# Stick-breaking attention: causal mask moved from GpSimd gate multiplies to a TensorE bias matmul, with Vector step order and head-preparation steps rescheduled

A Trainium2 kernel in raw Bass, reviewed for correctness before it was run.

## The reference

~~~python
import jax
import jax.numpy as jnp
from jax import lax
import numpy as np
D_MODEL = 1024
BATCH = 1
SEQ = 2048
DEPTH = 1
CHUNK = 64
MEM_LEN = 256
EPS = 1e-6
SB_HEAD_DIM = 64
SB_WIDTH = D_MODEL // 2
SB_HEADS = SB_WIDTH // SB_HEAD_DIM
SB_BLOCK = 128
LRU_WIDTH = D_MODEL // 4
LRU_BLOCKS = 4
LRU_BLOCK_DIM = LRU_WIDTH // LRU_BLOCKS
LRU_CONV = 4
LRU_C = 8.0
LRU_A_MIN = 0.9
LRU_A_MAX = 0.999
SG_WIDTH = D_MODEL // 4
SG_GROUPS = 4
SG_GROUP_DIM = SG_WIDTH // SG_GROUPS
SG_CHUNK = 128
MIX_WIDTH = SB_WIDTH + LRU_WIDTH + SG_WIDTH
IN_WIDTH = 3 * SB_WIDTH + 2 * LRU_WIDTH + 2 * SG_WIDTH
XA_HEADS = 4
XA_HEAD_DIM = D_MODEL // XA_HEADS
D_FF = ((8 * D_MODEL // 3 + 127) // 128) * 128
FFN_CONV = 3
kernel_name = 'hybrid_sb_rglru_sgmlp_block'
def _rms(x):
    xf = x.astype(jnp.float32)
    return xf * lax.rsqrt(jnp.mean(xf * xf, axis=-1, keepdims=True) + EPS)
def rmsnorm(x, g):
    return (_rms(x) * g.astype(jnp.float32)).astype(x.dtype)
def causal_dwconv(x, w, b):
    k, c = w.shape
    y = lax.conv_general_dilated(x, w[:, None, :].astype(x.dtype), window_strides=(1,), padding=[(k - 1, 0)], dimension_numbers=('NWC', 'WIO', 'NWC'), feature_group_count=c)
    return y + b.astype(x.dtype)
def stick_breaking_attention(q, k, v):
    seq = q.shape[2]
    scale = q.shape[-1] ** -0.5
    outs = []
    for blk in range(seq // SB_BLOCK):
        q0 = blk * SB_BLOCK
        q1 = q0 + SB_BLOCK
        z = jnp.einsum('bhqd,bhkd->bhqk', q[:, :, q0:q1], k[:, :, :q1]).astype(jnp.float32) * scale
        t_idx = q0 + jnp.arange(SB_BLOCK)[:, None]
        s_idx = jnp.arange(q1)[None, :]
        mask = s_idx < t_idx
        log_stay = jnp.where(mask, jax.nn.log_sigmoid(-z), 0.0)
        tail = lax.cumsum(log_stay, axis=3, reverse=True) - log_stay
        w = jnp.where(mask, jnp.exp(jax.nn.log_sigmoid(z) + tail), 0.0)
        outs.append(jnp.einsum('bhqk,bhkd->bhqd', w.astype(v.dtype), v[:, :, :q1]))
    return jnp.concatenate(outs, axis=2)
def rg_lru(x, w_a, b_a, w_x, b_x, lam):
    bsz, seq, c = x.shape
    xf = x.astype(jnp.float32)
    xb = xf.reshape(bsz, seq, LRU_BLOCKS, LRU_BLOCK_DIM)
    r = jax.nn.sigmoid(jnp.einsum('bsnc,ncd->bsnd', xb, w_a.astype(jnp.float32)).reshape(bsz, seq, c) + b_a.astype(jnp.float32))
    i = jax.nn.sigmoid(jnp.einsum('bsnc,ncd->bsnd', xb, w_x.astype(jnp.float32)).reshape(bsz, seq, c) + b_x.astype(jnp.float32))
    log_a = -LRU_C * r * jax.nn.softplus(-lam.astype(jnp.float32))
    a = jnp.exp(log_a)
    u = jnp.sqrt(-jnp.expm1(2.0 * log_a)) * (i * xf)
    def combine(left, right):
        a_l, h_l = left
        a_r, h_r = right
        return a_l * a_r, a_r * h_l + h_r
    _, h = lax.associative_scan(combine, (a, u), axis=1)
    return h.astype(x.dtype)
def spatial_gating(u, v, g_v, w_s, b_s):
    bsz, seq, c = v.shape
    v = rmsnorm(v, g_v)
    vc = v.reshape(bsz, seq // SG_CHUNK, SG_CHUNK, SG_GROUPS, SG_GROUP_DIM)
    pos = jnp.arange(SG_CHUNK)
    mask = (pos[None, :] // CHUNK) <= (pos[:, None] // CHUNK)
    w = jnp.where(mask[None], w_s, 0.0).astype(v.dtype)
    mixed = jnp.einsum('gij,bnjgc->bnigc', w, vc) + jnp.transpose(b_s)[None, None, :, :, None].astype(v.dtype)
    return u * mixed.reshape(bsz, seq, c)
def hybrid_mixer(h, w_in, lru_conv_w, lru_conv_b, lru_w_a, lru_b_a, lru_w_x, lru_b_x, lru_lambda, sg_norm, sg_w, sg_b, mix_norm, w_out):
    bsz, seq, _ = h.shape
    p = h @ w_in
    cuts = np.cumsum([SB_WIDTH, SB_WIDTH, SB_WIDTH, LRU_WIDTH, LRU_WIDTH, SG_WIDTH]).tolist()
    q, k, v, xr, yg, su, sv = jnp.split(p, cuts, axis=-1)
    def heads(t):
        return t.reshape(bsz, seq, SB_HEADS, SB_HEAD_DIM).transpose(0, 2, 1, 3)
    a_out = stick_breaking_attention(heads(q), heads(k), heads(v)).transpose(0, 2, 1, 3).reshape(bsz, seq, SB_WIDTH)
    b_out = rg_lru(causal_dwconv(xr, lru_conv_w, lru_conv_b), lru_w_a, lru_b_a, lru_w_x, lru_b_x, lru_lambda) * jax.nn.gelu(yg)
    c_out = spatial_gating(jax.nn.gelu(su), jax.nn.gelu(sv), sg_norm, sg_w, sg_b)
    mixed = jnp.concatenate([_rms(a_out), _rms(b_out), _rms(c_out)], axis=-1) * mix_norm.astype(jnp.float32)
    return mixed.astype(h.dtype) @ w_out
def memory_cross_attention(h, mem_n, w_q, w_kv, w_o):
    bsz, seq, _ = h.shape
    q = (h @ w_q).reshape(bsz, seq, XA_HEADS, XA_HEAD_DIM)
    k, v = jnp.split(mem_n @ w_kv, 2, axis=-1)
    k = k.reshape(bsz, -1, XA_HEADS, XA_HEAD_DIM)
    v = v.reshape(bsz, -1, XA_HEADS, XA_HEAD_DIM)
    s = jnp.einsum('bshd,bmhd->bhsm', q, k).astype(jnp.float32) * (XA_HEAD_DIM ** -0.5)
    pr = jax.nn.softmax(s, axis=-1).astype(v.dtype)
    o = jnp.einsum('bhsm,bmhd->bshd', pr, v).reshape(bsz, seq, D_MODEL)
    return o @ w_o
def conv_gated_ffn(h, w_up, conv_w, conv_b, w_down):
    z = causal_dwconv(h @ w_up, conv_w, conv_b)
    g, up = jnp.split(z, 2, axis=-1)
    return (jax.nn.gelu(g) * up) @ w_down
def setup_inputs(seed: int = 0) -> dict:
    key = jax.random.key(seed)
    ks = jax.random.split(key, 32)
    L = DEPTH
    def normal(i, shape, scale):
        return scale * jax.random.normal(ks[i], shape, jnp.float32)
    def gain(i, n):
        return 1.0 + 0.05 * jax.random.normal(ks[i], (L, n), jnp.float32)
    a0 = jax.random.uniform(ks[10], (L, LRU_WIDTH), jnp.float32, LRU_A_MIN, LRU_A_MAX)
    s = a0 ** (1.0 / LRU_C)
    lam = jnp.log(s) - jnp.log1p(-s)
    return {
        'x': normal(0, (BATCH, SEQ, D_MODEL), 1.0),
        'mem': normal(1, (BATCH, MEM_LEN, D_MODEL), 1.0),
        'norm_mix_pre': gain(2, D_MODEL),
        'w_in': normal(3, (L, D_MODEL, IN_WIDTH), D_MODEL ** -0.5),
        'lru_conv_w': normal(4, (L, LRU_CONV, LRU_WIDTH), LRU_CONV ** -0.5),
        'lru_conv_b': normal(5, (L, LRU_WIDTH), 0.1),
        'lru_w_a': normal(6, (L, LRU_BLOCKS, LRU_BLOCK_DIM, LRU_BLOCK_DIM), LRU_BLOCK_DIM ** -0.5),
        'lru_b_a': normal(7, (L, LRU_WIDTH), 0.1),
        'lru_w_x': normal(8, (L, LRU_BLOCKS, LRU_BLOCK_DIM, LRU_BLOCK_DIM), LRU_BLOCK_DIM ** -0.5),
        'lru_b_x': normal(9, (L, LRU_WIDTH), 0.1),
        'lru_lambda': lam,
        'sg_norm': gain(11, SG_WIDTH),
        'sg_w': normal(12, (L, SG_GROUPS, SG_CHUNK, SG_CHUNK), 0.5 * SG_CHUNK ** -0.5),
        'sg_b': 1.0 + normal(13, (L, SG_GROUPS, SG_CHUNK), 0.1),
        'mix_norm': gain(14, MIX_WIDTH),
        'w_out': normal(15, (L, MIX_WIDTH, D_MODEL), MIX_WIDTH ** -0.5),
        'norm_mix_post': gain(16, D_MODEL),
        'norm_xa_pre': gain(17, D_MODEL),
        'norm_mem': gain(18, D_MODEL),
        'xa_w_q': normal(19, (L, D_MODEL, D_MODEL), D_MODEL ** -0.5),
        'xa_w_kv': normal(20, (L, D_MODEL, 2 * D_MODEL), D_MODEL ** -0.5),
        'xa_w_o': normal(21, (L, D_MODEL, D_MODEL), D_MODEL ** -0.5),
        'norm_xa_post': gain(22, D_MODEL),
        'norm_ffn_pre': gain(23, D_MODEL),
        'ffn_w_up': normal(24, (L, D_MODEL, 2 * D_FF), D_MODEL ** -0.5),
        'ffn_conv_w': normal(25, (L, FFN_CONV, 2 * D_FF), FFN_CONV ** -0.5),
        'ffn_conv_b': normal(26, (L, 2 * D_FF), 0.1),
        'ffn_w_down': normal(27, (L, D_FF, D_MODEL), D_FF ** -0.5),
        'norm_ffn_post': gain(28, D_MODEL),
    }
def reference(x, mem, norm_mix_pre, w_in, lru_conv_w, lru_conv_b, lru_w_a, lru_b_a, lru_w_x, lru_b_x, lru_lambda, sg_norm, sg_w, sg_b, mix_norm, w_out, norm_mix_post, norm_xa_pre, norm_mem, xa_w_q, xa_w_kv, xa_w_o, norm_xa_post, norm_ffn_pre, ffn_w_up, ffn_conv_w, ffn_conv_b, ffn_w_down, norm_ffn_post):
    for l in range(DEPTH):
        h = rmsnorm(x, norm_mix_pre[l])
        y = hybrid_mixer(h, w_in[l], lru_conv_w[l], lru_conv_b[l], lru_w_a[l], lru_b_a[l], lru_w_x[l], lru_b_x[l], lru_lambda[l], sg_norm[l], sg_w[l], sg_b[l], mix_norm[l], w_out[l])
        x = x + rmsnorm(y, norm_mix_post[l])
        h = rmsnorm(x, norm_xa_pre[l])
        y = memory_cross_attention(h, rmsnorm(mem, norm_mem[l]), xa_w_q[l], xa_w_kv[l], xa_w_o[l])
        x = x + rmsnorm(y, norm_xa_post[l])
        h = rmsnorm(x, norm_ffn_pre[l])
        y = conv_gated_ffn(h, ffn_w_up[l], ffn_conv_w[l], ffn_conv_b[l], ffn_w_down[l])
        x = x + rmsnorm(y, norm_ffn_post[l])
    return x
_drawn_inputs = setup_inputs
def setup_inputs(seed=0):
    import zlib
    import numpy as np
    out = dict(_drawn_inputs(seed))
    spreads = {}
    factors = {'lru_b_a': 6.159, 'lru_b_x': 3.965, 'sg_norm': 7.075}
    for name, (base, spread) in spreads.items():
        noise = np.random.default_rng([zlib.crc32(name.encode()), seed]).standard_normal(out[name].shape)
        drawn = base * np.exp(spread * noise) if base else spread * noise
        out[name] = jnp.asarray(drawn.astype(out[name].dtype))
    for name, factor in factors.items():
        out[name] = (out[name] * factor).astype(out[name].dtype)
    return out
~~~

## The kernel before

This version passed the check below.

Parts that the change does not touch are left out, as marked.

~~~python
import concourse.bass as bass
from concourse import mybir
from contextlib import ExitStack
F32 = mybir.dt.float32
F32R = mybir.dt.float32r
ACT = mybir.ActivationFunctionType
ALU = mybir.AluOpType
AX = mybir.AxisListType
P = 128
BANK = 512
SEQ, D = 2048, 1024
KD = D // P
TT = SEQ // P
NB = SEQ // BANK
TPB = BANK // P
MEM = 256
EPS = 1e-6
HEADS, HD = 8, 64
SBW = HEADS * HD
LRU, SG = 256, 256
LT = LRU // P
CONV = 4
LRU_C = 8.0
SGG, SGD = 4, 64
CHUNK = 64
COL_Q, COL_K, COL_V, COL_XR, COL_YG, COL_SU = 0, 512, 1024, 1536, 1792, 2048
XH, XHD = 4, 256
XK = XHD // P
MT = MEM // P
DFF = 2816
FT = DFF // P
FCONV = 3
ONE, ONE_DMA = 1, 16
class Space:
    SMALL = 640
# ... lines 36 to 48 left out
    def sb(self, name, shape, dt=F32, side=None):
# ... lines 50 to 59 left out
        return self.ctx.enter_context(self.nc.sbuf_tensor(f"{self.stage}_{name}", shape, dt, side=side))
    def sem(self, name):
        self.sems.append(self.nc.alloc_semaphore(f"{self.stage}_{name}"))
# ... lines 63 to 74 left out
def split_products(nc, out, terms, start, stop):
# ... lines 76 to 80 left out
    return last
def pairs(eng, n, body):
    if n > 2:
        with eng.Fori(0, n // 2 - 1) as i:
            body(i, False)
    body(n // 2 - 1, True)
def norm_transpose(nc, PS, ident, within, stage, src, gain, hi, lo, tokens, room=None, own=None):
    width = min(BANK // 2, tokens)
    groups, tiles = tokens // width, width // P
    N = groups * tiles
    OWN = min(N, 4) if room is None or room.shape[1] <= N else 0
    AHEAD = 2
    with Space(nc, stage, within) as S:
# ... lines 94 to 100 left out
        RING = len(x)
# ... lines 102 to 151 left out
        def _(dve):
            nc.vector.memset(eps[:, :], EPS).then_inc(eps_set, 1)
            def normalize(n):
                dve.wait_ge(rooted, n + 1)
                nc.vector.reciprocal(rt[:, n:n + 1], rt[:, n:n + 1]).then_inc(inverted, 1)
                dve.wait_ge(inverted, n + 1)
                nc.vector.tensor_scalar(x[n % RING], x[n % RING], rt[:, n:n + 1], None, ALU.mult).then_inc(normed, 1)
            for t in range(min(N, AHEAD * tiles)):
                normalize(t)
# ... lines 161 to 184 left out
def weight_units(nc, PS, within, stage, hi, lo, tokens, units, out, res, ready, raw=None):
    width = min(BANK, tokens)
    nb = tokens // width
    with Space(nc, stage, within) as S:
# ... lines 189 to 231 left out
        def _(act):
            def split(u, s, first):
                act.wait_ge(raw_in[s], u * 8 + (16 - 8 * s))
                if not first:
                    act.wait_ge(summed, nb * (u - 1))
                nc.scalar.activation(whi[:, s], raw[:, s], ACT.Copy).then_inc(hi_ready, 1)
            def read_out(u, s, first):
                if not first:
                    act.wait_ge(stored[s], u * 8 - 8 * s)
                for b in range(half):
                    act.wait_ge(summed, nb * u + b + 1)
                    nc.scalar.activation(res[:, s, b * width:(b + 1) * width], PS[:, banks(s) + b, 0:width],
                                         ACT.Copy).then_inc(act_out, 1)
            split(0, 0, True)
            def body(i, last):
# ... lines 247 to 310 left out
def token_units(nc, PS, within, stage, hi, lo, tokens, W, col, step, out, ready=(), room=None, room_ready=None):
    tiles = tokens // P
    with Space(nc, stage, within) as S:
# ... lines 314 to 349 left out
        def _(act):
            if room is not None:
                act.wait_ge(*room_ready[1])
            with act.Fori(0, 2) as u:
                for k in range(KD):
# ... lines 355 to 357 left out
                    else:
                        act.wait_ge(summed, u * tiles + ONE)
                    nc.scalar.activation(whi[:, k], raw[:, k % 2], ACT.Copy).then_inc(hi_ready, 1)
        @block.vector
        def _(dve):
# ... lines 363 to 376 left out
            for t in range(tiles):
                read_out(1, t)
        @block.tensor
        def _(pe):
            for sem, count in ready:
                pe.wait_ge(sem, count)
            with pe.Fori(0, 2) as u:
                for t in range(tiles):
                    bank = PS[:, t % 8]
                    part = slice(t * P, (t + 1) * P)
                    if t >= 8:
                        pe.wait_ge(copied, u * tiles + t - 7 + ONE)
                    else:
                        pe.wait_ge(copied, u * max(tiles + t - 7, t + 1) + ONE)
                    for k in range(KD):
                        if t == 0:
                            pe.wait_ge(w_ready, u * KD + k + 1 + ONE)
                        last = split_products(nc, bank, [(hi[:, k, part], lo[:, k, part], whi[:, k], wlo[:, k])],
                                              k == 0, k == KD - 1)
                        if t == tiles - 1 and k < KD - 1:
                            last.then_inc(used, 1)
                    last.then_inc(summed, 1)
def stick_breaking(nc, PS, ident, qk, v, out):
    groups = list(range(NB - 1, -1, -1))
    chunks = [(q, c, r, min(TPB, TPB * q + r + 1 - TPB * c)) for q in groups for c in range(q, -1, -1)
              for r in range(TPB)]
    blocks = [(q, c, TPB * c + j) for q in groups for c in range(q, -1, -1) for j in range(TPB)]
    STEPS = len(chunks)
    GROUPS = len(groups)
    ends = [max(k for k, b in enumerate(blocks) if b[0] == q) for q in groups]
    LAG = 8
    CR = 5
    WR = 4
    VR = 4
    ZB = 4
    TB = 2
    OB = 2
    LATE = 2
    SCALE = HD ** -0.5
    with Space(nc, "sb") as S:
        qraw, kraw = S.sb("qraw", [P, SEQ]), S.sb("kraw", [P, SEQ])
        vraw = S.sb("vraw", [P, TT, HD])
        qs = S.sb("qs", [P, 2, SEQ], F32R)
        kh = S.sb("kh", [P, 2, SEQ], F32R)
        kl = S.sb("kl", [HD, 2, SEQ], F32R)
        vs = S.sb("vs", [P, 2, TT, 2 * HD], F32R)
        gates = S.sb("gates", [P, CR, 2, BANK])
        take, leave = gates[:, :, 0], gates[:, :, 1]
        stick = S.sb("stick", [P, TPB, SEQ + 1])
        w = S.sb("w", [P, WR, TPB, BANK])
        whi = S.sb("whi", [P, VR, BANK], F32R)
        wlo = S.sb("wlo", [P, VR, BANK], F32R)
        refill = S.sb("refill", [P, BANK])
        zero = S.sb("zero", [P, BANK])
        before = S.sb("before", [P, 2, P])
        olo = S.sb("olo", [HD, BANK])
        res = S.sb("res", [HD, 2, BANK])
        q_in, k_in, v_in, ticks = S.sem("q_in"), S.sem("k_in"), S.sem("v_in"), S.sem("ticks")
        set_up, mask_set = S.sem("set_up"), S.sem("mask_set")
        hi_cast, split_done = S.sem("hi_cast"), S.sem("split_done")
        z_ready, gates_ready, masked = S.sem("z_ready"), S.sem("gates_ready"), S.sem("masked")
        scanned, weighed = S.sem("scanned"), S.sem("weighed")
        turned, hi_ready, lo_ready, applied = S.sem("turned"), S.sem("hi_ready"), S.sem("lo_ready"), S.sem("applied")
        olo_ready, res_ready = S.sem("olo_ready"), S.sem("res_ready")
        stored = [S.sem("stored0"), S.sem("stored1")]
        block = S.block()
        def w_slot(hs, k):
            return (hs * STEPS + k) // TPB % WR
        def columns(b):
            q, c, j = blocks[b]
            return max(0, j - TPB * q) * P
        def steps(i, last, chunk, turn, finish, prepare=None, at=()):
            for hs in range(2):
                h = 2 * i + hs
                for k in range(STEPS):
                    ahead = k + LAG
                    if ahead < STEPS:
                        chunk(h, hs, ahead)
                    elif not (last and hs == 1):
                        chunk(h + 1, 1 - hs, ahead - STEPS)
                    turn(h, hs, k)
                    if k - FINISH in ends:
                        finish(h, ends.index(k - FINISH))
                    if k == FINISH - 1 and hs == 1:
                        finish(h - 1, GROUPS - 1)
                    if prepare and k in at and not (last and hs == 1):
                        prepare(h + 1, 1 - hs, at.index(k))
                if hs == 1:
                    finish(h, GROUPS - 1)
        FINISH = 4
        @block.sync
        def _(sp):
            def load(h):
                for half in range(2):
                    rows = slice(half * HD, (half + 1) * HD)
                    sp.dma_start(qraw[rows, :], qk[bass.ds(h * HD, HD), :]).then_inc(q_in, 16)
                    sp.dma_start(kraw[rows, :], qk[bass.ds(h * HD + SBW, HD), :]).then_inc(k_in, 16)
                sp.dma_start(vraw[:, :, :], v[:, bass.ds(h * HD, HD)].rearrange("(t p) d -> p t d", p=P))\
                  .then_inc(v_in, 16)
# ... lines 476 to 485 left out
            load(0)
            pairs(sp, HEADS, body)
            for s in range(2):
                sp.wait_ge(stored[s], 16 * HEADS * GROUPS // 2 + ONE_DMA)
        @block.scalar
        def _(act):
            def prepare(h, hs, part):
                if part == 0:
                    act.wait_ge(q_in, 32 * h + 32)
                    nc.scalar.activation(qs[:, hs], qraw[:, :], ACT.Copy).then_inc(hi_cast, 1)
                elif part == 1:
                    act.wait_ge(k_in, 32 * h + 32)
                    nc.scalar.activation(kh[:, hs], kraw[:, :], ACT.Copy).then_inc(hi_cast, 1)
                else:
                    act.wait_ge(v_in, 16 * h + 16)
                    nc.scalar.activation(vs[:, hs, :, 0:HD], vraw[:, :, :], ACT.Copy).then_inc(hi_cast, 1)
            def chunk(h, hs, k):
                q, c, r, n = chunks[k]
                g = h * STEPS + k
                act.wait_ge(z_ready, g + 1)
                act.wait_ge(weighed, g + 1)
                z = PS[:, k % ZB, 0:n * P]
                nc.scalar.activation(leave[:, k % CR, 0:n * P], z, ACT.Sigmoid, scale=-SCALE)
                nc.scalar.activation(take[:, k % CR, 0:n * P], z, ACT.Sigmoid, scale=SCALE).then_inc(gates_ready, 1)
            def cast(h, hs, k):
                b = h * STEPS + k
                c0 = columns(k)
                act.wait_ge(turned, b + 1 + WR * TPB)
                act.wait_ge(applied, b + 1)
                nc.scalar.activation(whi[:, k % VR, c0:BANK], PS[:, ZB + k % TB, c0:BANK], ACT.Copy)\
                  .then_inc(hi_ready, 1)
            def finish(h, n):
                act.wait_ge(applied, VR + h * STEPS + ends[n] + 1)
                act.wait_ge(res_ready, h * GROUPS + n + OB)
                nc.scalar.activation(olo[:, :], PS[HD:P, ZB + TB + n % 2], ACT.Copy).then_inc(olo_ready, 1)
            for part in range(3):
                prepare(0, 0, part)
            for k in range(LAG):
                chunk(0, 0, k)
            pairs(act, HEADS, lambda i, last: steps(i, last, chunk, cast, finish, prepare, (6, 9, 12)))
        @block.vector
        def _(dve):
            nc.vector.memset(zero[:, :], 0.0)
            nc.vector.memset(stick[:, :, :], 1.0).then_inc(set_up, 1)
            dve.wait_ge(set_up, 1)
            def split(h, hs, part):
                dve.wait_ge(hi_cast, 3 * h + part + 1)
                to, raw, hi = [(qs[HD:P, hs], qraw[HD:P, :], qs[HD:P, hs]), (kl[:, hs], kraw[0:HD, :], kh[0:HD, hs]),
                               (vs[:, hs, :, HD:2 * HD], vraw[:, :, :], vs[:, hs, :, 0:HD])][part]
                nc.vector.tensor_tensor(to, raw, f32(hi), ALU.subtract).then_inc(split_done, 1)
            def scan(h, hs, k):
                q, c, r, n = chunks[k]
                g = h * STEPS + k
                if c == q:
                    dve.wait_ge(masked, h * TT + (NB - 1 - q) * TPB + r + 1)
                    dve.wait_ge(weighed, g + CR - (TPB - 1))
                else:
                    dve.wait_ge(gates_ready, g + 1 + ZB)
                    dve.wait_ge(scanned, g - (TPB - 1))
                a, b = c * BANK, c * BANK + n * P
                rev = slice(n * P - 1, None, -1)
                plus = refill[:, BANK - n * P:BANK][:, rev] if c == q else zero[:, 0:n * P]
                nc.vector.tensor_tensor_scan(stick[:, r, a:b][:, rev], leave[:, k % CR, 0:n * P][:, rev], plus,
                                             1.0 if c == q else stick[:, r, b:b + 1], ALU.mult, ALU.add)\
                  .then_inc(scanned, 1)
            def remainder(h, hs, k):
                c0 = columns(k)
                dve.wait_ge(hi_ready, h * STEPS + k + 1)
                nc.vector.tensor_tensor(wlo[:, k % VR, c0:BANK], PS[:, ZB + k % TB, c0:BANK],
                                        f32(whi[:, k % VR, c0:BANK]), ALU.subtract).then_inc(lo_ready, 1)
            def finish(h, n):
                dve.wait_ge(olo_ready, h * GROUPS + n + 1)
                dve.wait_ge(stored[n % 2], h * 32 + 16 * (n // 2) + ONE_DMA)
                nc.vector.tensor_tensor(res[:, n % 2], PS[0:HD, ZB + TB + n % 2], olo[:, :], ALU.add)\
                  .then_inc(res_ready, 1)
            for part in range(3):
                split(0, 0, part)
            dve.wait_ge(mask_set, 2)
            for k in range(LAG):
                scan(0, 0, k)
            pairs(dve, HEADS, lambda i, last: steps(i, last, scan, remainder, finish, split, (7, 10, 13)))
        @block.gpsimd
        def _(pool):
            nc.gpsimd.memset(before[:, :, :], 1.0)
            nc.gpsimd.memset(refill[:, :], 0.0).then_inc(mask_set, 1)
            pool.wait_ge(mask_set, 1)
            nc.gpsimd.affine_select(out=before[:, :, :], in_=before[:, :, :], pattern=[[0, 2], [-1, P]],
                                    compare_op=ALU.is_gt, fill=0.0, base=0, channel_multiplier=1)
            nc.gpsimd.affine_select(out=refill[:, BANK - P:], in_=refill[:, BANK - P:], pattern=[[-1, P]],
                                    compare_op=ALU.is_gt, fill=1.0, base=0, channel_multiplier=1)\
              .then_inc(mask_set, 1)
            pool.wait_ge(mask_set, 2)
            pool.sem_inc(weighed, CR)
            pool.sem_inc(turned, WR * TPB)
            pool.sem_inc(applied, VR)
            pool.sem_inc(gates_ready, ZB)
            pool.sem_inc(lo_ready, TB)
            pool.sem_inc(res_ready, OB)
            for s in range(2):
                pool.sem_inc(stored[s], ONE_DMA)
            def mask(h, k):
                q, c, r, n = chunks[k]
                if c < q:
                    return
                pool.wait_ge(gates_ready, h * STEPS + k + 1 + ZB)
                part = slice((n - 1) * P, n * P)
                nc.gpsimd.tensor_tensor(gates[:, k % CR, :, part], gates[:, k % CR, :, part], before[:, :, :], ALU.mult)\
                  .then_inc(masked, 1)
            def weigh(h, hs, k):
                q, c, r, n = chunks[k]
                g = h * STEPS + k
                pool.wait_ge(scanned, g + 1)
                a = c * BANK
                if r == 0:
                    pool.wait_ge(turned, g + TPB)
                nc.gpsimd.tensor_tensor(w[:, w_slot(hs, k), r, 0:n * P], take[:, k % CR, 0:n * P],
                                        stick[:, r, a + 1:a + n * P + 1], ALU.mult).then_inc(weighed, 1)
            with pool.Fori(0, HEADS // 2) as i:
                for hs in range(2):
                    for k in range(STEPS):
                        mask(2 * i + hs, k)
                        if k:
                            weigh(2 * i + hs, hs, k - 1)
                        elif hs:
                            weigh(2 * i, 0, STEPS - 1)
                weigh(2 * i + 1, 1, STEPS - 1)
        @block.tensor
        def _(pe):
            def chunk(h, hs, k):
                q, c, r, n = chunks[k]
                if k == 0:
                    pe.wait_ge(split_done, 3 * h + 2)
                pe.wait_ge(gates_ready, h * STEPS + k + 1)
                z = PS[:, k % ZB, 0:n * P]
                t = slice((TPB * q + r) * P, (TPB * q + r + 1) * P)
                keys = slice(c * BANK, c * BANK + n * P)
                nc.tensor.matmul(z, qs[:, hs, t], kh[:, hs, keys], start=True, stop=False)
                nc.tensor.matmul(z, qs[0:HD, hs, t], kl[:, hs, keys], start=False, stop=True).then_inc(z_ready, 1)
            def apply(h, hs, k):
                q, c, j = blocks[k]
                n = groups.index(q)
                c0 = columns(k)
                first, last = (k == 0 or k - 1 in ends), k in ends
                if first:
                    pe.wait_ge(res_ready, h * GROUPS + n + 1)
                if k == 0:
                    pe.wait_ge(split_done, 3 * h + 3)
                pe.wait_ge(lo_ready, h * STEPS + k + 1 + TB)
                bank = PS[:, ZB + TB + n % 2, c0:BANK]
                if not last:
                    nc.tensor.matmul(bank, vs[:, hs, j, :], whi[:, k % VR, c0:BANK], start=first, stop=False)
                done = nc.tensor.matmul(bank[0:HD], vs[:, hs, j, 0:HD], wlo[:, k % VR, c0:BANK], start=False, stop=False)
                if last:
                    done = nc.tensor.matmul(bank, vs[:, hs, j, :], whi[:, k % VR, c0:BANK], start=False, stop=True)
                done.then_inc(applied, 1)
            waiting = []
            def turn(h, hs, k):
                q, c, j = blocks[k]
                if k % TPB == 0:
                    pe.wait_ge(weighed, CR + h * STEPS + k + TPB)
                pe.wait_ge(lo_ready, h * STEPS + k + 1)
                for r in range(columns(k) // P, TPB):
                    done = nc.tensor.transpose(PS[:, ZB + k % TB, r * P:(r + 1) * P],
                                               w[:, w_slot(hs, k), r, (j - TPB * c) * P:(j - TPB * c + 1) * P], ident[:, :])
                done.then_inc(turned, 1)
                waiting.append((h, hs, k))
                if len(waiting) > LATE:
                    apply(*waiting.pop(0))
            def body(i, last):
                steps(i, last, chunk, turn, lambda h, n: None)
                while waiting:
                    apply(*waiting.pop(0))
            for k in range(LAG):
                chunk(0, 0, k)
            pairs(pe, HEADS, body)
def project_resident(nc, PS, stage, actT, W, post, residual, out, gain=None):
    TB = 2
    WB = TB * P
    BLOCKS = SEQ // WB
    SEGS = [(0, SBW // P), (SBW // P, LT), (SBW // P + LT, LT)]
    with Space(nc, stage) as S:
        wraw = S.sb("wraw", [P, 2, D])
        whi, wlo = S.sb("whi", [P, KD, D], F32R), S.sb("wlo", [P, KD, D], F32R)
        a = S.sb("a", [P, 2, KD, WB])
        ahi, alo = S.sb("ahi", [P, 2, KD, WB], F32R), S.sb("alo", [P, 2, KD, WB], F32R)
        xres, y = S.sb("xres", [P, 2, TB, D]), S.sb("y", [P, 2, TB, D])
        junk, gB = S.sb("junk", [P, D]), S.sb("gB", [P, D])
        ss, rt, eps = S.sb("ss", [P, 2, TB]), S.sb("rt", [P, 2, TB]), S.sb("eps", [P, 1])
        w_in = [S.sem("w_in0"), S.sem("w_in1")]
        a_in, x_in, stored = ([S.sem(f"{n}{s}") for s in range(2)] for n in ("a_in", "x_in", "stored"))
        g_in, set_up, ticks = S.sem("g_in"), S.sem("set_up"), S.sem("ticks")
# ... lines 677 to 687 left out
        SETS = 1 if gain is None else 3
        block = S.block()
        def steps(eng, stages):
            def body(i, last):
                for s in range(2):
                    for what, ahead in stages:
                        if not last or s + ahead < 2:
                            what(2 * i + s + ahead, (s + ahead) % 2)
            pairs(eng, BLOCKS, body)
        def tile_banks(t):
            return PS[:, 2 * t:2 * t + 2].rearrange("p b n -> p (b n)")
# ... lines 699 to 730 left out
        def _(act):
# ... lines 732 to 741 left out
            def a_cast(b, s, first=False):
# ... lines 743 to 746 left out
                if not first:
                    act.wait_ge(summed, TB * b - TB)
                nc.scalar.activation(ahi[:, s], a[:, s], ACT.Copy).then_inc(a_hi, 1)
            def w_cast(k):
                act.wait_ge(w_in[k % 2], 16 * (k // 2) + 16)
# ... lines 752 to 784 left out
        def _(dve):
# ... lines 786 to 803 left out
            def norm_tiles(b, s):
                for t in range(TB):
# ... lines 806 to 811 left out
                    nc.vector.scalar_tensor_tensor(out=y[:, s, t], in0=tile_banks(t), scalar=rt[:, s, t:t + 1],
                                                   in1=gB[:, :], op0=ALU.mult, op1=ALU.mult).then_inc(freed, 1)
            if gain is not None:
                dve.wait_ge(gT_in, 16)
# ... lines 816 to 828 left out
        def _(pool):
            def pair_up(b, s, first=False):
                pool.wait_ge(a_squared, b + 1)
                if not first:
                    pool.wait_ge(averaged, b)
                nc.gpsimd.tensor_tensor(pair[:, :, :], sq[:, 0::2], sq[:, 1::2], ALU.add).then_inc(paired, 1)
            def normalize(b, s):
                pool.wait_ge(a_inverted, b + 1)
# ... lines 837 to 840 left out
            def add(b, s):
                pool.wait_ge(x_in[s], 8 * b + 16 - 8 * s)
                for t in range(TB):
                    pool.wait_ge(freed, TB * b + t + 1 + TB)
                    nc.gpsimd.tensor_tensor(y[:, s, t], y[:, s, t], xres[:, s, t], ALU.add).then_inc(finished, 1)
            pool.sem_inc(squared, ONE)
            for s in range(2):
# ... lines 848 to 898 left out
def project_after(nc, PS, within, stage, actT, W, K, post, residual, out, xres, y, sq_gB, whi, wlo, sq_gB_free,
                  y_free_at, banks_read, act_stored):
    with Space(nc, stage, within) as S:
# ... lines 902 to 916 left out
        RING = 2
        LEAD = 4
# ... lines 919 to 947 left out
        def lead_load(sp, k):
            sp.wait_ge(*act_stored(k + 1))
            load(sp, 0, k)
            if k == 1:
                for ahead in range(2, LEAD):
                    sp.wait_ge(lo_ready, ahead - 1 + RING)
                    load(sp, 0, ahead)
        def cast(act, k):
            s = k % 2
            nc.scalar.activation(whi[:, s], wraw[:, s], ACT.Copy)
            nc.scalar.activation(ahi[:, s], araw[:, s], ACT.Copy).then_inc(hi_ready, 1)
        def lead_hi(act, k):
            act.wait_ge(w_in[k], 32)
# ... lines 961 to 968 left out
        def add():
# ... lines 970 to 1000 left out
            def _(act):
# ... lines 1002 to 1009 left out
                def evacuate(g, t):
                    act.wait_ge(summed, g * TPB + t + 1 + ONE)
                    act.wait_ge(y_free, g * TPB + t + 1)
                    nc.scalar.activation(y[:, t, 0:BANK], PS[:, 2 * t], ACT.Copy).then_inc(act_freed, 1)
                def root(g, t):
                    act.wait_ge(act_freed, g * TPB + t + 1 + TPB)
# ... lines 1016 to 1025 left out
            def _(dve):
# ... lines 1027 to 1034 left out
                def norm(g, t):
# ... lines 1036 to 1039 left out
                    nc.vector.scalar_tensor_tensor(out=y[:, t], in0=y[:, t], scalar=rt[:, t:t + 1], in1=gB,
                                                   op0=ALU.mult, op1=ALU.mult).then_inc(y_ready, 1)
                    dve.wait_ge(x_in[t], g * 16 + 16)
                    dve.wait_ge(y_ready, n + 1 + TPB)
# ... lines 1044 to 1071 left out
def ffn_up(nc, PS, within, stage, hi, lo, W, conv_w, conv_b, out, c, ready, follow):
    HALO = FCONV - 1
    with Space(nc, stage, within) as S:
# ... lines 1075 to 1086 left out
        U = 2 * FT
# ... lines 1088 to 1122 left out
        def _(act):
            def split(i, s, first):
                act.wait_ge(raw_in[s], 16 * i + 16)
                if not first:
                    act.wait_ge(summed, NB * (2 * i + s - 1))
                nc.scalar.activation(whi[:, s], raw[:, s], ACT.Copy).then_inc(hi_ready, 1)
            def copy(i, s):
                act.wait_ge(taps, 6 * i + 3 * s + ONE)
# ... lines 1131 to 1156 left out
        def _(dve):
# ... lines 1158 to 1161 left out
            def conv(i, s):
# ... lines 1163 to 1168 left out
                nc.vector.tensor_scalar(c[:, s], z[:, s, HALO:HALO + SEQ], cw[:, HALO, s, bass.ds(i, 1)],
                                        cb[:, s, bass.ds(i, 1)], ALU.mult, ALU.add).then_inc(taps, 1)
                for j in range(HALO):
                    dve.wait_ge(taps, n + j + 1 + ONE)
                    nc.vector.scalar_tensor_tensor(out=c[:, s], in0=z[:, s, j:j + SEQ], scalar=cw[:, j, s, bass.ds(i, 1)],
                                                   in1=c[:, s], op0=ALU.mult, op1=ALU.add).then_inc(taps, 1)
            def body(i, last):
                conv(i, 0)
# ... lines 1177 to 1185 left out
                dve.wait_ge(taps, 6 * i + 6 + ONE)
                nc.vector.tensor_tensor(c[:, 1], c[:, 1], c[:, 0], ALU.mult).then_inc(done, 1)
            split(0, 0)
            split(0, 1)
# ... lines 1190 to 1210 left out
def cross_attention(nc, PS, ident, qT_d, kT_d, v_d, out):
    SCALE = XHD ** -0.5
    N = XH * NB
    with Space(nc, "xa") as S:
# ... lines 1215 to 1232 left out
        TURNED, OUT = 4, 6
        def scores(s):
            return PS[:, 2 * s:2 * s + 2].rearrange("p b (t m) -> p (b t) m", m=MEM)
        def steps(eng, stages):
            def body(b, last):
                for h in range(XH):
# ... lines 1239 to 1281 left out
        def _(act):
            def q_cast(n, h, first=False):
                s = h % 2
                act.wait_ge(q_in[s], 8 * n + 16 - 8 * s)
                if not first:
                    act.wait_ge(scored, n - 1)
                nc.scalar.activation(qh[:, s], qraw[:, s], ACT.Copy).then_inc(cast, 1)
            def exponent(n, h, first=False):
                s = h % 2
# ... lines 1291 to 1296 left out
            def p_cast(n, h, first=False):
# ... lines 1298 to 1300 left out
                for m in range(MT):
                    act.wait_ge(turned, n * MT + m + 1)
                    nc.scalar.activation(ph[:, s, m], PS[:, TURNED + m], ACT.Copy).then_inc(p_hi, 1)
            def read_out(n, h):
                act.wait_ge(res_free, n + 1)
                for d in range(XK):
                    act.wait_ge(summed, n * XK + d + 1 + ONE)
                    nc.scalar.activation(res[:, h % 2, d], PS[:, OUT + d], ACT.Copy).then_inc(copied, 1)
            act.wait_ge(k_in, 16)
            nc.scalar.activation(kh[:, :, :], kraw[:, :, :], ACT.Copy).then_inc(kv_cast, 1)
            q_cast(0, 0, True)
            q_cast(1, 1, True)
            act.wait_ge(v_in, 32)
            nc.scalar.activation(vh[:, :, :], vraw[:, :, :], ACT.Copy).then_inc(kv_cast, 1)
            exponent(0, 0, True)
            q_cast(2, 2)
# ... lines 1317 to 1320 left out
        def _(dve):
            def q_rest(n, h):
                s = h % 2
                dve.wait_ge(cast, n + 1)
                nc.vector.tensor_tensor(ql[:, s], qraw[:, s], f32(qh[:, s]), ALU.subtract).then_inc(split, 1)
            def softmax(n, h):
# ... lines 1327 to 1329 left out
                dve.wait_ge(peaked, n * 2 + 1)
                nc.vector.tensor_scalar(peak[:, s], peak[:, s], -SCALE, None, ALU.mult).then_inc(peaked, 1)
                dve.wait_ge(raised, (n + 1) * TPB)
                nc.vector.reciprocal(total[:, s], total[:, s]).then_inc(inverted, 1)
# ... lines 1334 to 1354 left out
        def _(pe):
            def score(n, h, first=False):
# ... lines 1357 to 1365 left out
                last.then_inc(scored, 1)
            def turn(n, h, first=False):
                pe.wait_ge(scaled, (n + 1) * TPB)
                if not first:
# ... lines 1370 to 1391 left out
def rg_lru(nc, PS, within, meanwhile, r_gi, proj, conv_w, conv_b, w_a, b_a, w_x, b_x, lam, out):
    HALO = CONV - 1
    with Space(nc, "rg", within) as S:
# ... lines 1395 to 1407 left out
        NBL = P // SGD
# ... lines 1409 to 1423 left out
        def _(pool):
            nc.gpsimd.memset(wa[:, :, :], 0.0)
            nc.gpsimd.memset(wx[:, :, :], 0.0).then_inc(zeroed, 1)
            pool.dma_start(x[:, :, HALO:], proj[0:LRU, :].rearrange("(m p) t -> p m t", p=P)).then_inc(x_in, 16)
        def linked(dve, ins):
# ... lines 1429 to 1478 left out
        def _(act):
            act.wait_ge(c_in, 16 * 8)
            n = 0
            for m in range(LT):
                for dst, bias in ((r, ba), (gi, bx)):
                    for b in range(NB):
                        n += 1
                        act.wait_ge(summed, n)
                        nc.scalar.activation(dst[:, m, b * BANK:(b + 1) * BANK], PS[:, (n - 1) % 8], ACT.Sigmoid,
                                             bias=bias[:, m:m + 1]).then_inc(gates, 1)
            act.wait_ge(step, 13)
            act.wait_ge(gates, n)
            for m in range(LT):
                nc.scalar.activation(th[:, m], r[:, m], ACT.Tanh, scale=spl[:, m:m + 1]).then_inc(tanhed, 1)
# ... lines 1493 to 1505 left out
        def _(dve):
            def link(ins):
                linked(dve, ins)
            for m in range(LT):
                dve.wait_ge(gates, 2 * NB * (m + 1))
                link(nc.vector.tensor_tensor(gi[:, m], gi[:, m], xc[:, m], ALU.mult))
            for m in range(LT):
                dve.wait_ge(squares, m + 1)
                nc.vector.scalar_tensor_tensor(out=th[:, m], in0=x[:, m, HALO:], scalar=1.0, in1=th[:, m],
                                               op0=ALU.add, op1=ALU.mult).then_inc(prod, 1)
            for m in range(LT):
                dve.wait_ge(root2, m + 1)
                link(nc.vector.tensor_tensor(gi[:, m], gi[:, m], th[:, m], ALU.mult))
                link(nc.vector.tensor_tensor_scan(xc[:, m], r[:, m], gi[:, m], 0.0, ALU.mult, ALU.add))
                dve.wait_ge(gelud, m + 1)
                nc.vector.tensor_tensor(xc[:, m], xc[:, m], y[:, m], ALU.mult).then_inc(hs, 1)
        @block.tensor
        def _(pe):
# ... lines 1524 to 1527 left out
            for m in range(LT):
                pe.wait_ge(conved, m + 1)
                for w in (wa, wx):
                    for b in range(NB):
                        if n >= 8:
                            pe.wait_ge(gates, n - 7)
                        nc.tensor.matmul(PS[:, n % 8], w[:, m], xc[:, m, b * BANK:(b + 1) * BANK], start=True, stop=True)\
                          .then_inc(summed, 1)
                        n += 1
    return [(gates, 2 * LT * NB)], (hs, LT)
def spatial_gating(nc, PS, ident, within, ready, uv, gain, w_s, b_s, out):
    with Space(nc, "sg", within) as S:
# ... lines 1540 to 1552 left out
        HT = TT // 2
# ... lines 1554 to 1565 left out
        def _(act):
            act.wait_ge(x_in, 16)
            nc.scalar.activation(g[:, 0:HT], g[:, 0:HT], ACT.Gelu_apprx_tanh).then_inc(gelud, 1)
            nc.scalar.activation(g[:, HT:TT], g[:, HT:TT], ACT.Gelu_apprx_tanh).then_inc(gelud, 1)
            act.wait_ge(gelud, 2)
            for t in range(TT):
                if t:
                    act.wait_ge(squared, t)
                nc.scalar.activation(sq[:, :], g[:, t, SG:], ACT.Square, accum_out=ss[:, t:t + 1]).then_inc(squared, 1)
            act.wait_ge(squared, TT)
            act.wait_ge(eps_set, 1)
            nc.scalar.activation(rt[:, :], ss[:, :], ACT.Sqrt, bias=eps[:, :], scale=1.0 / SG).then_inc(rooted, 1)
            for m in range(LT):
                for b in range(NB):
                    n = m * NB + b
                    act.wait_ge(turned, n + 1)
                    nc.scalar.activation(res[:, m, b * BANK:(b + 1) * BANK], PS[:, n % 4], ACT.Copy).then_inc(copied, 1)
        @block.vector
        def _(dve):
# ... lines 1585 to 1593 left out
            for t in range(TT):
                nc.vector.scalar_tensor_tensor(out=vn[:, t], in0=g[:, t, SG:], scalar=rt[:, t:t + 1], in1=gB[:, :],
                                               op0=ALU.mult, op1=ALU.mult).then_inc(normed, 1)
            for half in range(2):
                for i in range(SGG):
# ... lines 1599 to 1629 left out
def program(nc, A, out):
    def scratch(name, shape):
        return nc.dram_tensor(name, shape, F32, kind="Internal").ap()
# ... lines 1633 to 1638 left out
    with ExitStack() as ctx:
        PS = ctx.enter_context(nc.psum_tensor("PS", [P, 8, BANK], F32))
        ident = ctx.enter_context(nc.sbuf_tensor("ident", [P, P], F32))
        Space.small, Space.used = ctx.enter_context(nc.sbuf_tensor("small", [P, Space.SMALL], F32)), 0
        ident_set = ctx.enter_context(nc.semaphore("ident_set"))
        with nc.Block() as block:
            @block.gpsimd
            def _(pool):
                nc.gpsimd.memset(ident[:, :], 0.0).then_inc(ident_set, 1)
                pool.wait_ge(ident_set, 1)
                nc.gpsimd.affine_select(out=ident[:, :], in_=ident[:, :], pattern=[[-1, P]], compare_op=ALU.not_equal,
                                        fill=1.0, base=0, channel_multiplier=1).then_inc(ident_set, 1)
                pool.wait_ge(ident_set, 2)
        def normed(stage, tokens):
            S = Space(nc, stage)
# ... lines 1654 to 1657 left out
        with Space(nc, "h1") as H:
            hi, lo = H.sb("hi", [P, KD, SEQ], F32R), H.sb("lo", [P, KD, SEQ], F32R)
            W = A["w_in"][0]
# ... lines 1661 to 1667 left out
        with Space(nc, "mx") as S:
# ... lines 1669 to 1671 left out
            W = A["xa_w_kv"][0]
# ... lines 1673 to 1681 left out
            with nc.sbuf_tensor("r_gi", [P, 2 * LT, SEQ], F32, side="right") as r_gi:
# ... lines 1683 to 1696 left out
        with S:
            with nc.sbuf_tensor("n3_x", [P, 5, D], F32, side="right") as x:
# ... lines 1699 to 1704 left out
_INS = ["x", "mem", "norm_mix_pre", "w_in", "lru_conv_w", "lru_conv_b", "lru_w_a", "lru_b_a", "lru_w_x", "lru_b_x",
# ... lines 1706 to 1708 left out
def kernel(**inputs):
# ... lines 1710 to 1715 left out
    for name in _INS:
        a = _np.ascontiguousarray(inputs[name])
        arrays[f"in_{name}_dram"] = a
        args[name] = nc.dram_tensor(f"in_{name}_dram", a.shape, _mybir.dt.from_np(a.dtype), kind="ExternalInput").ap()
    out = nc.dram_tensor("out_0_dram", (1, SEQ, D), F32, kind="ExternalOutput").ap()
# ... lines 1721 to 1724 left out
~~~

## The change

The causal mask of the diagonal blocks is no longer applied to the gates by GpSimd. TensorE adds a large negative constant to the masked scores through an identity matmul, so the two sigmoids give exactly 1 and 0 there and the scan needs no refill operand. That removes one GpSimd pass and one semaphore hop from every diagonal chunk. Vector now does the remainder of a step before its scan, and the split of the next head's operands moves to steps 16, 20 and 24.

~~~diff
--- before.py
+++ after.py
@@ -412,8 +412,9 @@
     TB = 2
     OB = 2
     LATE = 2
     SCALE = HD ** -0.5
+    BARRED = -2.0 ** 24
     with Space(nc, "sb") as S:
         qraw, kraw = S.sb("qraw", [P, SEQ]), S.sb("kraw", [P, SEQ])
         vraw = S.sb("vraw", [P, TT, HD])
         qs = S.sb("qs", [P, 2, SEQ], F32R)
@@ -425,17 +426,17 @@
         stick = S.sb("stick", [P, TPB, SEQ + 1])
         w = S.sb("w", [P, WR, TPB, BANK])
         whi = S.sb("whi", [P, VR, BANK], F32R)
         wlo = S.sb("wlo", [P, VR, BANK], F32R)
-        refill = S.sb("refill", [P, BANK])
         zero = S.sb("zero", [P, BANK])
-        before = S.sb("before", [P, 2, P])
+        barred = S.sb("barred", [P, P])
+        barred_r, ident_r = S.sb("barred_r", [P, P], F32R), S.sb("ident_r", [P, P], F32R)
         olo = S.sb("olo", [HD, BANK])
         res = S.sb("res", [HD, 2, BANK])
         q_in, k_in, v_in, ticks = S.sem("q_in"), S.sem("k_in"), S.sem("v_in"), S.sem("ticks")
         set_up, mask_set = S.sem("set_up"), S.sem("mask_set")
         hi_cast, split_done = S.sem("hi_cast"), S.sem("split_done")
-        z_ready, gates_ready, masked = S.sem("z_ready"), S.sem("gates_ready"), S.sem("masked")
+        z_ready, gates_ready = S.sem("z_ready"), S.sem("gates_ready")
         scanned, weighed = S.sem("scanned"), S.sem("weighed")
         turned, hi_ready, lo_ready, applied = S.sem("turned"), S.sem("hi_ready"), S.sem("lo_ready"), S.sem("applied")
         olo_ready, res_ready = S.sem("olo_ready"), S.sem("res_ready")
         stored = [S.sem("stored0"), S.sem("stored1")]
@@ -444,18 +445,21 @@
             return (hs * STEPS + k) // TPB % WR
         def columns(b):
             q, c, j = blocks[b]
             return max(0, j - TPB * q) * P
-        def steps(i, last, chunk, turn, finish, prepare=None, at=()):
+        def steps(i, last, chunk, turn, finish, prepare=None, at=(), turn_first=False):
             for hs in range(2):
                 h = 2 * i + hs
                 for k in range(STEPS):
+                    if turn_first:
+                        turn(h, hs, k)
                     ahead = k + LAG
                     if ahead < STEPS:
                         chunk(h, hs, ahead)
                     elif not (last and hs == 1):
                         chunk(h + 1, 1 - hs, ahead - STEPS)
-                    turn(h, hs, k)
+                    if not turn_first:
+                        turn(h, hs, k)
                     if k - FINISH in ends:
                         finish(h, ends.index(k - FINISH))
                     if k == FINISH - 1 and hs == 1:
                         finish(h - 1, GROUPS - 1)
@@ -517,13 +521,16 @@
             def finish(h, n):
                 act.wait_ge(applied, VR + h * STEPS + ends[n] + 1)
                 act.wait_ge(res_ready, h * GROUPS + n + OB)
                 nc.scalar.activation(olo[:, :], PS[HD:P, ZB + TB + n % 2], ACT.Copy).then_inc(olo_ready, 1)
+            act.wait_ge(mask_set, 2)
+            nc.scalar.activation(ident_r[:, :], ident[:, :], ACT.Copy)
+            nc.scalar.activation(barred_r[:, :], barred[:, :], ACT.Copy).then_inc(mask_set, 1)
             for part in range(3):
                 prepare(0, 0, part)
             for k in range(LAG):
                 chunk(0, 0, k)
-            pairs(act, HEADS, lambda i, last: steps(i, last, chunk, cast, finish, prepare, (6, 9, 12)))
+            pairs(act, HEADS, lambda i, last: steps(i, last, chunk, cast, finish, prepare, (16, 20, 24)))
         @block.vector
         def _(dve):
             nc.vector.memset(zero[:, :], 0.0)
             nc.vector.memset(stick[:, :, :], 1.0).then_inc(set_up, 1)
@@ -535,18 +542,16 @@
                 nc.vector.tensor_tensor(to, raw, f32(hi), ALU.subtract).then_inc(split_done, 1)
             def scan(h, hs, k):
                 q, c, r, n = chunks[k]
                 g = h * STEPS + k
+                dve.wait_ge(gates_ready, g + 1 + ZB)
                 if c == q:
-                    dve.wait_ge(masked, h * TT + (NB - 1 - q) * TPB + r + 1)
                     dve.wait_ge(weighed, g + CR - (TPB - 1))
                 else:
-                    dve.wait_ge(gates_ready, g + 1 + ZB)
                     dve.wait_ge(scanned, g - (TPB - 1))
                 a, b = c * BANK, c * BANK + n * P
                 rev = slice(n * P - 1, None, -1)
-                plus = refill[:, BANK - n * P:BANK][:, rev] if c == q else zero[:, 0:n * P]
-                nc.vector.tensor_tensor_scan(stick[:, r, a:b][:, rev], leave[:, k % CR, 0:n * P][:, rev], plus,
+                nc.vector.tensor_tensor_scan(stick[:, r, a:b][:, rev], leave[:, k % CR, 0:n * P][:, rev], zero[:, 0:n * P],
                                              1.0 if c == q else stick[:, r, b:b + 1], ALU.mult, ALU.add)\
                   .then_inc(scanned, 1)
             def remainder(h, hs, k):
                 c0 = columns(k)
@@ -559,39 +564,26 @@
                 nc.vector.tensor_tensor(res[:, n % 2], PS[0:HD, ZB + TB + n % 2], olo[:, :], ALU.add)\
                   .then_inc(res_ready, 1)
             for part in range(3):
                 split(0, 0, part)
-            dve.wait_ge(mask_set, 2)
             for k in range(LAG):
                 scan(0, 0, k)
-            pairs(dve, HEADS, lambda i, last: steps(i, last, scan, remainder, finish, split, (7, 10, 13)))
+            pairs(dve, HEADS, lambda i, last: steps(i, last, scan, remainder, finish, split, (16, 20, 24), True))
         @block.gpsimd
         def _(pool):
-            nc.gpsimd.memset(before[:, :, :], 1.0)
-            nc.gpsimd.memset(refill[:, :], 0.0).then_inc(mask_set, 1)
+            nc.gpsimd.memset(barred[:, :], 0.0).then_inc(mask_set, 1)
             pool.wait_ge(mask_set, 1)
-            nc.gpsimd.affine_select(out=before[:, :, :], in_=before[:, :, :], pattern=[[0, 2], [-1, P]],
-                                    compare_op=ALU.is_gt, fill=0.0, base=0, channel_multiplier=1)
-            nc.gpsimd.affine_select(out=refill[:, BANK - P:], in_=refill[:, BANK - P:], pattern=[[-1, P]],
-                                    compare_op=ALU.is_gt, fill=1.0, base=0, channel_multiplier=1)\
+            nc.gpsimd.affine_select(out=barred[:, :], in_=barred[:, :], pattern=[[-1, P]],
+                                    compare_op=ALU.is_gt, fill=BARRED, base=0, channel_multiplier=1)\
               .then_inc(mask_set, 1)
-            pool.wait_ge(mask_set, 2)
             pool.sem_inc(weighed, CR)
             pool.sem_inc(turned, WR * TPB)
             pool.sem_inc(applied, VR)
             pool.sem_inc(gates_ready, ZB)
             pool.sem_inc(lo_ready, TB)
             pool.sem_inc(res_ready, OB)
             for s in range(2):
                 pool.sem_inc(stored[s], ONE_DMA)
-            def mask(h, k):
-                q, c, r, n = chunks[k]
-                if c < q:
-                    return
-                pool.wait_ge(gates_ready, h * STEPS + k + 1 + ZB)
-                part = slice((n - 1) * P, n * P)
-                nc.gpsimd.tensor_tensor(gates[:, k % CR, :, part], gates[:, k % CR, :, part], before[:, :, :], ALU.mult)\
-                  .then_inc(masked, 1)
             def weigh(h, hs, k):
                 q, c, r, n = chunks[k]
                 g = h * STEPS + k
                 pool.wait_ge(scanned, g + 1)
@@ -602,14 +594,9 @@
                                         stick[:, r, a + 1:a + n * P + 1], ALU.mult).then_inc(weighed, 1)
             with pool.Fori(0, HEADS // 2) as i:
                 for hs in range(2):
                     for k in range(STEPS):
-                        mask(2 * i + hs, k)
-                        if k:
-                            weigh(2 * i + hs, hs, k - 1)
-                        elif hs:
-                            weigh(2 * i, 0, STEPS - 1)
-                weigh(2 * i + 1, 1, STEPS - 1)
+                        weigh(2 * i + hs, hs, k)
         @block.tensor
         def _(pe):
             def chunk(h, hs, k):
                 q, c, r, n = chunks[k]
@@ -619,8 +606,10 @@
                 z = PS[:, k % ZB, 0:n * P]
                 t = slice((TPB * q + r) * P, (TPB * q + r + 1) * P)
                 keys = slice(c * BANK, c * BANK + n * P)
                 nc.tensor.matmul(z, qs[:, hs, t], kh[:, hs, keys], start=True, stop=False)
+                if c == q:
+                    nc.tensor.matmul(z[:, (n - 1) * P:n * P], ident_r[:, :], barred_r[:, :], start=False, stop=False)
                 nc.tensor.matmul(z, qs[0:HD, hs, t], kl[:, hs, keys], start=False, stop=True).then_inc(z_ready, 1)
             def apply(h, hs, k):
                 q, c, j = blocks[k]
                 n = groups.index(q)
@@ -654,8 +643,9 @@
             def body(i, last):
                 steps(i, last, chunk, turn, lambda h, n: None)
                 while waiting:
                     apply(*waiting.pop(0))
+            pe.wait_ge(mask_set, 3)
             for k in range(LAG):
                 chunk(0, 0, k)
             pairs(pe, HEADS, body)
 def project_resident(nc, PS, stage, actT, W, post, residual, out, gain=None):
~~~

## The check

The check is the build for the chip, then a run in the instruction-level simulator with its race detector on. The run must end, and the outputs must be finite and agree with the reference within bounds. The ways it can end:

A. it passes
B. a data race: two accesses to the same memory (SBUF, PSUM or DRAM) that nothing orders, a PSUM bank conflict among them
C. a semaphore race: a wait that different increments can meet, or an increment or clear that is not ordered with a wait and can change what the wait sees
D. deadlock or hang: instructions wait on each other for ever, whether the build finds the cycle, the simulator stops, or the run times out
E. NaN or inf turns up in an output or on the way
F. wrong values: finite, but they differ from the reference by more than the check allows
G. a read of memory that was never written or still holds another tile's data, or an access out of bounds
H. the build refuses the kernel: no space, an operand or instruction that the hardware rules do not allow, or a check of the builder such as low-precision accumulation
I. the chip stops the program with an error

## The review, before the run

**Mask values.** `affine_select` keeps 0 where p − j > 0 and otherwise fills `BARRED`, which is −(2**24). Partition is the query and column the key, so this is the reference's `s_idx < t_idx`. `ident_r` as the stationary operand returns `barred_r` unchanged. 1.0 and −2^24 are powers of two, so the F32R cast loses nothing.

For a diagonal chunk n = r + 1, so `z[:, (n - 1) * P:n * P]` is key block 4q + r, the query's own block. A masked score becomes about −2^21 after `SCALE`. `leave` saturates to 1 and `take` to 0. The scan starts at 1.0, so it holds 1 through the masked keys, as `refill` used to do. An overflowing exp inside a sigmoid model would still give 0, not NaN.

**Stale column.** `weigh` reads `stick` up to column a + nP, which a diagonal scan does not write. The column holds the 1.0 memset or an older finite value, and `take` there is 0. This is as before.

**PSUM group.** The first matmul has `start=True` over all of z. The mask matmul and the `kl` matmul accumulate inside it. `apply` already accumulates into column subsets of an open group, and N = 128 F32R matmuls already ran. Bank reuse still rests on `pe.wait_ge(gates_ready, h * STEPS + k + 1)`, which is ACT's chunk g − 4.

**`mask_set`.** Pool's memset makes 1, the select 2, ACT's second copy 3. Pool waits for 1, ACT for 2, PE for 3, so each value has one possible history. The `ident_r` copy has no increment but precedes the `barred_r` copy on ACT, the same pattern as `leave` before `take`. Dropping Pool's wait for 2 is harmless because Pool never reads `barred` again.

**Gates.** Pool reads `take` after `scanned` ≥ g + 1. The scan waited for `gates_ready` ≥ g + 1 + ZB, which is the increment on the `take` activation. Refill of a slot waits for `weighed` ≥ g + 1, so weigh g − 5 is done. No use of `masked`, `before` or `refill` remains.

**`stick` reuse.** A diagonal scan waits for `weighed` ≥ g + 2, so weigh g − 4 is done. For c < q, with g0 the group's first chunk, the last readers of the range in the previous group are weighs g0 + r − 4(c+1) and, for column a when c ≥ 1, g0 + r − 4c. Both are at most g0 + r − 4, already covered by that group's diagonal scans. The initial-value read waits for scan g − 4.

**Vector order; this deserves the least trust.** At step k, remainder(k) needs cast(k), which on ACT follows chunk(k+8). That chunk needs PE chunk(k+8), hence ACT chunk(k+4), and weigh(k+3), hence scan(k+3). Vector has already issued scans through k + 7.

turn(k) needs weigh(k+3) and remainder(k−2), both earlier. weigh(k+3) needs turns only through k − 10. scan(k+8) then needs at most weigh(k+4). No cycle appears. At the end of a pair, PE's flush needs remainder(39), which now comes earlier on Vector.

**Finish.** ends are 15, 27, 35, 39, so finishes fall at steps 19, 31 and 39, and after the last. PE's first apply of each group needs the finish two groups back, which comes before it in every case.

**Preparation at 16, 20, 24.** The next head's first PE chunk is at step 32, so `split_done` arrives in time. The overwritten qs/kh/vs slot belongs to head h − 1. By step 16 ACT has consumed later `z_ready` counts, and its last finish waited for that head's final apply. The load was already available by step 6 in the passing version, before any finish of the same head.

**Pool loop.** `w_slot` repeats every 20 groups modulo 4, so it stays aligned across trips. `turned` ≥ g + TPB frees exactly block g − 13, the last user of the slot.

**Space.** 3 KiB per partition is removed and 1.5 KiB added. The allocator body is not shown, which leaves a little doubt.

Chances: A 88%, B 3%, C 1%, D 3%, E 1%, F 2%, G 0.5%, H 1%, I 0.5%.

Forecast: A

## The result

The version passed the check.

## Why

**Scores bank.** Each chunk owns one bank, `z = PS[:, k % ZB, 0:n * P]`. The group opens with `start=True` over all of z, and the mask matmul joins with `start=False, stop=False`. Unmasked scores get exactly 0 added, and masked ones get −2^24. The slip would be `start=True` on the mask matmul. By the Trainium skill's PSUM page, that clears the written-bits of the whole bank over the quadrants written. On the chip the `kl` matmul would then overwrite the earlier key blocks, and the diagonal block would lose its `kh` product: finite, wrong values (not run).

**Mask shape.** `affine_select` keeps 0 where p − j > 0, with query p and key j. A diagonal chunk has n = r + 1, so the last 128 columns are the query's own block. `SCALE` is 1/8, so masked scores reach about −2^21. There `leave` becomes 1 and `take` becomes 0, which replaces both `before` and `refill`. `is_ge` in place of `is_gt` would let each query see itself (not run).

**Mask set-up.** `mask_set` gets one increment from each of Pool's memset, Pool's select and ACT's `barred_r` copy, in that chain. PE waits for 3. The uncounted `ident_r` copy stands before the counted one on ACT. The passing version relied on the same form with `leave` before `take`.

**Gates without the Pool pass.** The scan now always has `dve.wait_ge(gates_ready, g + 1 + ZB)`. The initial ZB is included, so this means chunk g itself. Without the `+ ZB`, it could pass four chunks early and read gates ACT had not finished writing (not run). Pool reads `take` after `scanned` ≥ g + 1. ACT refills the slot after `weighed` ≥ g + 1, which with CR = 5 means weigh g − 5.

**`stick`.** A diagonal scan waits for `weighed` ≥ g + 2, so weigh g − 4 is done. The previous group's last reader of any range that the r-th row of scans rewrites is at most g0 + r − 4, so these diagonal waits cover the later chunks too.

**Vector order.** In code order ACT runs chunk(k+8) and then cast(k), while Vector now runs remainder(k) and then scan(k+8). Vector waits at remainder(k) for cast(k). ACT's chunk(k+8) needs weigh(k+3), hence scan(k+3), and Vector has already issued scans through k + 7. No cycle forms.

**Preparation at 16, 20, 24.** PE's first chunk of the next head is at step 32 and waits for `split_done` of parts 0 and 1. In each step `prepare` follows `chunk`, so those two parts must stand at step 31 or earlier. At step 32, ACT would wait in chunk for `z_ready`, PE for `split_done`, and Vector, in remainder(32) ahead of its split, for a cast(32) that ACT had not reached: a deadlock (not run). Overwriting slot 1 − hs at step 16 is safe, because ACT has by then seen `z_ready` counts of the current head.

**Not settled.** The sync engine's waits are partly left out. Whether the later splits can delay a reload of `qraw`, and any store queued behind it, is not shown. The run ended, so no such cycle exists in the simulator. No error size is printed, so the margin against the bounds is unknown. No run isolates any one of the edits.

## On a chip

The masking needs Sigmoid at about ±2^21 to saturate to exactly 1 and 0, or very near it, since `leave` is multiplied over up to 128 masked keys; the Trainium skill's activation-table page gives large inputs a saturation cubic, but nothing shown gives Sigmoid's values there. How the chip's F32R matmul treats the 2^24 constant and the identity is also not shown, though their nonzero entries are powers of two in size.

## The review in hindsight

The forecast was right. The deciding step was the one it trusted least: it listed what cast(k), chunk(k+8) and weigh(k+3) need, and found that "Vector has already issued scans through k + 7". That closes the deadlock question for the new Vector order with numbers. The mask was also traced to its orientation and to n = r + 1.

One argument was thinner than the rest. For the moved preparation it showed that the load arrives in time, but not what the later `split_done` does to stores that may queue behind the next load. Vector's `dve.wait_ge(stored[n % 2], h * 32 + 16 * (n // 2) + ONE_DMA)` needs the previous head's third store at step 19, before the last split at step 24. The sync lines that would close this are left out, so only the run settles it. It also did not state the bound on parts 0 and 1, step 31; it named the first chunk at step 32 and noted that `split_done` "arrives in time".

The space sum, 3 KiB removed against 1.5 KiB added, was correct.

## What to carry to other kernels

When a mask moves into a matmul accumulation group, check that while the group is open in the bank only its first matmul carries the start flag, since it clears written-bits over the whole bank and the quadrants written. When two steps on one engine swap places, list what each waits for across all engines and compare it with what the waiting engine has already issued. When preparation moves later in a pipeline, find the first consumer's step and whether the preparing engine blocks on that consumer earlier in the same step.
